# Start of the expert phase re-sequenced: second-half gather and spread, window copies, late gate vectors and their buffers

A Trainium2 kernel in raw Bass, reviewed for correctness before it was run.

## The reference

~~~python
import math
import jax
import jax.numpy as jnp
from jax import lax
import numpy as np
D_MODEL = 1024
BATCH = 1
SEQ = 256
DEPTH = 2
GRID_W = 64
CTX_LEN = 256
N_MIXERS = 2
N_ATTN_LAYERS = (DEPTH + 1) // 2
N_POOL_LAYERS = DEPTH // 2
N_MOD = 6
N_HEADS = 8
HEAD_DIM = 64
V_DIM = 2 * HEAD_DIM
ROPE_THETA = 10000.0
Q_BLOCK = 128
POOL_WINDOWS = (2, 4, 8, 16)
N_POOL_GROUPS = 4
POOL_GROUP_DIM = D_MODEL // N_POOL_GROUPS
N_EXPERTS = 32
N_EXPERT_GROUPS = 4
EXPERTS_PER_GROUP = N_EXPERTS // N_EXPERT_GROUPS
TOP_K = 2
D_EXPERT = D_MODEL // 2
MOE_BLOCK = 256
NORM_EPS = 1e-6
kernel_name = 'hybrid_diffattn_pool_moe_dit'
def rms_norm(x, gain):
    xf = x.astype(jnp.float32)
    y = xf * lax.rsqrt(jnp.mean(xf * xf, axis=-1, keepdims=True) + NORM_EPS)
    return (y * gain.astype(jnp.float32)).astype(x.dtype)
def modulate(h, shift, scale):
    return h * (1 + scale) + shift
def rope_2d_tables(n_tokens, dtype):
    rows = n_tokens // GRID_W
    row = jnp.repeat(jnp.arange(rows, dtype=jnp.float32), GRID_W)
    col = jnp.tile(jnp.arange(GRID_W, dtype=jnp.float32), rows)
    half = HEAD_DIM // 2
    inv_freq = ROPE_THETA ** (-jnp.arange(0, half, 2, dtype=jnp.float32) / half)
    ang_r = row[:, None] * inv_freq
    ang_c = col[:, None] * inv_freq
    ang = jnp.concatenate([ang_r, ang_r, ang_c, ang_c], axis=-1)
    return jnp.cos(ang).astype(dtype), jnp.sin(ang).astype(dtype)
def apply_rope_2d(x, cos, sin):
    x1, x2, x3, x4 = jnp.split(x, 4, axis=-1)
    rot = jnp.concatenate([-x2, x1, -x4, x3], axis=-1)
    return x * cos + rot * sin
def diff_attention(h, hc, w_in, w_out, q_gain, k_gain, lam, lam_init, sub_gain, cos, sin, ctx_out):
    B, L, D = h.shape
    C = hc.shape[1]
    def qk_heads(t, n):
        return t.reshape(B, n, N_HEADS, 2, HEAD_DIM).transpose(0, 2, 3, 1, 4)
    def v_heads(t, n):
        return t.reshape(B, n, N_HEADS, V_DIM).transpose(0, 2, 1, 3)
    q, k, v = jnp.split(h @ w_in, 3, axis=-1)
    q = apply_rope_2d(rms_norm(qk_heads(q, L), q_gain), cos, sin)
    k = apply_rope_2d(rms_norm(qk_heads(k, L), k_gain), cos, sin)
    v = v_heads(v, L)
    kc, vc = jnp.split(hc @ w_in[:, D:], 2, axis=-1)
    kc = rms_norm(qk_heads(kc, C), k_gain)
    vc = v_heads(vc, C)
    k_all = jnp.concatenate([k, kc], axis=3)
    v_all = jnp.concatenate([v, vc], axis=2)
    scale = HEAD_DIM ** -0.5
    def attend(q_blk, keys, vals):
        s = jnp.einsum('bhmqd,bhmkd->bhmqk', q_blk, keys).astype(jnp.float32) * scale
        p = jax.nn.softmax(s, axis=-1)
        w = (p[:, :, 0] - lam * p[:, :, 1]).astype(vals.dtype)
        return jnp.einsum('bhqk,bhkv->bhqv', w, vals)
    def finish(o):
        o = rms_norm(o, sub_gain) * (1 - lam_init)
        return o.reshape(o.shape[0], o.shape[1], N_HEADS * V_DIM) @ w_out
    n_blk = L // Q_BLOCK
    q_blocks = q.reshape(B, N_HEADS, 2, n_blk, Q_BLOCK, HEAD_DIM).transpose(3, 0, 1, 2, 4, 5)
    o = lax.map(lambda qb: attend(qb, k_all, v_all), q_blocks)
    y = finish(o.transpose(1, 0, 3, 2, 4).reshape(B, L, N_HEADS, V_DIM))
    yc = None
    if ctx_out:
        qc = rms_norm(qk_heads(hc @ w_in[:, :D], C), q_gain)
        yc = finish(attend(qc, kc, vc).transpose(0, 2, 1, 3))
    return y, yc
def pool_mixer(h, w_in, w_group, ch_scale, w_out):
    B, L, D = h.shape
    u = h @ w_in
    cs = jnp.concatenate([jnp.zeros((B, 1, D), jnp.float32),
                          jnp.cumsum(u.astype(jnp.float32), axis=1)], axis=1)
    t = jnp.arange(L)
    outs = []
    for g, win in enumerate(POOL_WINDOWS):
        sl = slice(g * POOL_GROUP_DIM, (g + 1) * POOL_GROUP_DIM)
        lo = jnp.maximum(t - win // 2, 0)
        hi = jnp.minimum(t + win // 2, L)
        cs_g = cs[:, :, sl]
        mean = (jnp.take(cs_g, hi, axis=1) - jnp.take(cs_g, lo, axis=1)) / (hi - lo).astype(jnp.float32)[None, :, None]
        d = (mean - u[:, :, sl].astype(jnp.float32)).astype(h.dtype)
        outs.append(d @ w_group[g])
    y = jnp.concatenate(outs, axis=-1) * ch_scale
    return y @ w_out
def route(h_flat, router_w, router_b):
    n = h_flat.shape[0]
    logits = (h_flat @ router_w).astype(jnp.float32) + router_b.astype(jnp.float32)
    probs = jax.nn.softmax(logits, axis=-1).reshape(n, N_EXPERT_GROUPS, EXPERTS_PER_GROUP)
    group_score = lax.top_k(probs, TOP_K)[0].sum(-1)
    g_sel = jnp.argmax(group_score, axis=-1)
    in_group = probs[jnp.arange(n), g_sel]
    vals, idx = lax.top_k(in_group, TOP_K)
    experts = g_sel[:, None] * EXPERTS_PER_GROUP + idx
    gates = vals / jnp.sum(vals, axis=-1, keepdims=True)
    return experts, gates
def moe(h_flat, router_w, router_b, w_gate, w_up, w_down):
    n, d = h_flat.shape
    experts, gates = route(h_flat, router_w, router_b)
    a = n * TOP_K
    flat_e = experts.reshape(-1)
    flat_tok = jnp.repeat(jnp.arange(n, dtype=jnp.int32), TOP_K)
    flat_gate = gates.reshape(-1)
    order = jnp.argsort(flat_e)
    sorted_e = flat_e[order]
    counts = jnp.bincount(flat_e, length=N_EXPERTS)
    padded = (counts + MOE_BLOCK - 1) // MOE_BLOCK * MOE_BLOCK
    start = jnp.cumsum(counts) - counts
    pad_end = jnp.cumsum(padded)
    pad_start = pad_end - padded
    dest = pad_start[sorted_e] + jnp.arange(a) - start[sorted_e]
    n_blocks = -(-a // MOE_BLOCK) + N_EXPERTS
    n_slots = n_blocks * MOE_BLOCK
    slot_tok = jnp.full((n_slots,), n, jnp.int32).at[dest].set(flat_tok[order])
    slot_gate = jnp.zeros((n_slots,), jnp.float32).at[dest].set(flat_gate[order])
    block_start = jnp.arange(n_blocks) * MOE_BLOCK
    block_e = jnp.minimum(jnp.sum(pad_end[None, :] <= block_start[:, None], axis=1), N_EXPERTS - 1)
    h_pad = jnp.concatenate([h_flat, jnp.zeros((1, d), h_flat.dtype)], axis=0)
    xs = h_pad[slot_tok].reshape(n_blocks, MOE_BLOCK, d)
    def expert_block(args):
        xb, e = args
        return (jax.nn.silu(xb @ w_gate[e]) * (xb @ w_up[e])) @ w_down[e]
    ys = lax.map(expert_block, (xs, block_e)).reshape(n_slots, d)
    ys = ys * slot_gate[:, None].astype(ys.dtype)
    return jax.ops.segment_sum(ys, slot_tok, num_segments=n + 1)[:n]
def setup_inputs(seed: int = 0) -> dict:
    key = jax.random.key(seed)
    ks = jax.random.split(key, 26)
    f32 = jnp.float32
    D = D_MODEL
    G = POOL_GROUP_DIM
    def nrm(k, shape, scale):
        return jax.random.normal(k, shape, f32) * scale
    return {
        'x': nrm(ks[0], (BATCH, SEQ, D), 1.0),
        'c': nrm(ks[1], (BATCH, D), 1.0),
        'ctx': nrm(ks[2], (BATCH, CTX_LEN, D), 1.0),
        'c_ctx': nrm(ks[3], (D,), 1.0),
        'ada_w': nrm(ks[4], (DEPTH, D, N_MOD * D), 0.5 * D ** -0.5),
        'ada_b': nrm(ks[5], (DEPTH, N_MOD * D), 0.01),
        'norm1_g': 1.0 + nrm(ks[6], (DEPTH, D), 0.05),
        'norm2_g': 1.0 + nrm(ks[7], (DEPTH, D), 0.05),
        'attn_w_in': nrm(ks[8], (N_ATTN_LAYERS, D, 3 * D), D ** -0.5),
        'attn_w_out': nrm(ks[9], (N_ATTN_LAYERS, N_HEADS * V_DIM, D), (N_HEADS * V_DIM) ** -0.5),
        'attn_q_gain': 1.0 + nrm(ks[10], (N_ATTN_LAYERS, HEAD_DIM), 0.05),
        'attn_k_gain': 1.0 + nrm(ks[11], (N_ATTN_LAYERS, HEAD_DIM), 0.05),
        'attn_lq1': nrm(ks[12], (N_ATTN_LAYERS, HEAD_DIM), 0.1),
        'attn_lk1': nrm(ks[13], (N_ATTN_LAYERS, HEAD_DIM), 0.1),
        'attn_lq2': nrm(ks[14], (N_ATTN_LAYERS, HEAD_DIM), 0.1),
        'attn_lk2': nrm(ks[15], (N_ATTN_LAYERS, HEAD_DIM), 0.1),
        'attn_sub_gain': 1.0 + nrm(ks[16], (N_ATTN_LAYERS, V_DIM), 0.05),
        'pool_w_in': nrm(ks[17], (N_POOL_LAYERS, D, D), D ** -0.5),
        'pool_w_group': nrm(ks[18], (N_POOL_LAYERS, N_POOL_GROUPS, G, G), G ** -0.5),
        'pool_scale': 1.0 + nrm(ks[19], (N_POOL_LAYERS, D), 0.1),
        'pool_w_out': nrm(ks[20], (N_POOL_LAYERS, D, D), D ** -0.5),
        'router_w': nrm(ks[21], (D, N_EXPERTS), D ** -0.5),
        'router_b': nrm(ks[22], (N_EXPERTS,), 0.01),
        'moe_w_gate': nrm(ks[23], (DEPTH, N_EXPERTS, D, D_EXPERT), D ** -0.5),
        'moe_w_up': nrm(ks[24], (DEPTH, N_EXPERTS, D, D_EXPERT), D ** -0.5),
        'moe_w_down': nrm(ks[25], (DEPTH, N_EXPERTS, D_EXPERT, D), D_EXPERT ** -0.5),
    }
def reference(x, c, ctx, c_ctx, ada_w, ada_b, norm1_g, norm2_g,
              attn_w_in, attn_w_out, attn_q_gain, attn_k_gain,
              attn_lq1, attn_lk1, attn_lq2, attn_lk2, attn_sub_gain,
              pool_w_in, pool_w_group, pool_scale, pool_w_out,
              router_w, router_b, moe_w_gate, moe_w_up, moe_w_down):
    B, L, D = x.shape
    cos, sin = rope_2d_tables(L, x.dtype)
    c_act = jax.nn.silu(c)
    cc_act = jax.nn.silu(c_ctx)
    for i in range(DEPTH):
        kind = i % N_MIXERS
        j = i // N_MIXERS
        update_ctx = any(l % N_MIXERS == 0 for l in range(i + 1, DEPTH))
        need_ctx_in = (kind == 0) or update_ctx
        mod = (c_act @ ada_w[i] + ada_b[i])[:, None, :]
        sh1, s1, g1, sh2, s2, g2 = jnp.split(mod, N_MOD, axis=-1)
        h = modulate(rms_norm(x, norm1_g[i]), sh1, s1)
        if need_ctx_in:
            mod_c = cc_act @ ada_w[i] + ada_b[i]
            csh1, cs1, cg1, csh2, cs2, cg2 = jnp.split(mod_c, N_MOD, axis=-1)
            hc = modulate(rms_norm(ctx, norm1_g[i]), csh1, cs1)
        if kind == 0:
            lam_init = 0.8 - 0.6 * math.exp(-0.3 * i)
            f32 = jnp.float32
            lam = (jnp.exp(jnp.sum(attn_lq1[j].astype(f32) * attn_lk1[j].astype(f32)))
                   - jnp.exp(jnp.sum(attn_lq2[j].astype(f32) * attn_lk2[j].astype(f32))) + lam_init)
            y, yc = diff_attention(h, hc, attn_w_in[j], attn_w_out[j], attn_q_gain[j], attn_k_gain[j],
                                   lam, lam_init, attn_sub_gain[j], cos, sin, update_ctx)
        else:
            y = pool_mixer(h, pool_w_in[j], pool_w_group[j], pool_scale[j], pool_w_out[j])
            yc = pool_mixer(hc, pool_w_in[j], pool_w_group[j], pool_scale[j], pool_w_out[j]) if update_ctx else None
        x = x + g1 * y
        h2 = modulate(rms_norm(x, norm2_g[i]), sh2, s2)
        if update_ctx:
            ctx = ctx + cg1 * yc
            h2c = modulate(rms_norm(ctx, norm2_g[i]), csh2, cs2)
            tokens = jnp.concatenate([h2.reshape(-1, D), h2c.reshape(-1, D)], axis=0)
            out = moe(tokens, router_w, router_b, moe_w_gate[i], moe_w_up[i], moe_w_down[i])
            x = x + g2 * out[:B * L].reshape(B, L, D)
            ctx = ctx + cg2 * out[B * L:].reshape(ctx.shape)
        else:
            out = moe(h2.reshape(-1, D), router_w, router_b, moe_w_gate[i], moe_w_up[i], moe_w_down[i])
            x = x + g2 * out.reshape(B, L, D)
    return x
_drawn_inputs = setup_inputs
def setup_inputs(seed=0):
    import zlib
    import numpy as np
    out = dict(_drawn_inputs(seed))
    spreads = {}
    factors = {'attn_q_gain': 5.665, 'attn_lq2': 8.0, 'router_b': 3.139}
    for name, (base, spread) in spreads.items():
        noise = np.random.default_rng([zlib.crc32(name.encode()), seed]).standard_normal(out[name].shape)
        drawn = base * np.exp(spread * noise) if base else spread * noise
        out[name] = jnp.asarray(drawn.astype(out[name].dtype))
    for name, factor in factors.items():
        out[name] = (out[name] * factor).astype(out[name].dtype)
    return out
~~~

## The kernel before

This version passed the check below.

Parts that the change does not touch are left out, as marked.

~~~python
import math
from contextlib import ExitStack
import numpy as np
import concourse.bass as bass
from concourse import mybir
F32 = mybir.dt.float32
BF16 = mybir.dt.bfloat16
F32R = mybir.dt.float32r
I32 = mybir.dt.int32
ALU = mybir.AluOpType
ACT = mybir.ActivationFunctionType
AX = mybir.AxisListType.X
P = 128
D = 1024
KC = D // P
SEQ = 256
NT = SEQ // P
HEADS, HD = 8, 64
EPS = 1e-6
LAM_INIT = 0.8 - 0.6 * math.exp(-0.3 * 0)
SCALE = HD ** -0.5
NE, NG, PER_G = 32, 4, 8
FF = 512
SLOTS = 64
OVER = (2 * SEQ) // (SLOTS + 1)
PAIR = 2 * SLOTS
BODY = 6
TURNS = NE // BODY
HALF = SEQ
WINDOWS = (2, 4, 8, 16)
POOL_ORDER = (6, 7, 4, 5, 2, 3, 0, 1)
PAD = max(WINDOWS) // 2
UP = SEQ + 2 * PAD
C_ID, C_TRI, C_ONES, C_COUNT = 0, 128, 256, 384
C_IOTA = 512
C_STACK = C_IOTA + HALF
C_W4 = C_STACK + 32
C_W32 = C_W4 + 4
C_DELTA = C_W32 + 32
N_CONST = C_DELTA + 32
C_DIAG = N_CONST
N_CONST_D = C_DIAG + 16
V_C, V_N1, V_N2, V_PS, V_SUB, V_ADA = 0, 16, 32, 48, 56, 57
N_VEC = V_ADA + 64
R_QG, R_KG, R_LQ, R_RB = 0, 64, 128, 384
N_ROW = 416
OUT_SCALE = 1 - LAM_INIT
PE_BLOCKS = (0, 1, 9, 10)
ADA_AT = {1: 9, 3: 10}
UNIT_LOADS = ((0, 2, 9), (1, 3, 10), ("k", 4, 5, 6, 7))
LATE = (8, 11)
TURN = {i: n for n, i in enumerate((0, 1, 2, 3, 4, 5, 6, 7, 9, 10, 8, 11))}
COL_PARTS = (0, 1, 3, 4)
SPREAD_PARTS = (3, 4)
SPREAD_COLS = [V_N2, V_N2 + 8] + [V_ADA + 8 * (4 * l + q) for l in range(2) for q in (2, 3)]
# ... lines 56 to 78 left out
def program(nc, x_d, ctx_d, ada_w, ada_b, w_in, w_out, pool_in, pool_grp, pool_out, router_w,
            w_gate, w_up, w_down, vec_d, row_d, const_d, rope_d, inv_n_d, out_d):
    stack = ExitStack()
    with stack:
        def sb(name, n, dt=F32):
            return stack.enter_context(nc.sbuf_tensor(name, [P, n], dt))
        def sem(name):
            return stack.enter_context(nc.semaphore(name))
        ring = sb("ring", 36864)
        X = sb("X", 2048)
        with nc.sbuf_tensor("HI", [P, 2048], F32R) as HI, nc.sbuf_tensor("AFTER_HI", [P, 4096], F32), \
                nc.sbuf_tensor("LO", [P, 2048], F32R) as LO, nc.sbuf_tensor("AFTER_LO", [P, 1536], F32), \
                nc.sbuf_tensor("PICK", [P, 512], F32R) as PICK:
            pass
        KQH = sb("KQH", 10240)
        KT = KQH[:, 0:4096]
        QT = KQH[:, 4096:6144]
        HT = KQH[:, 6144:10240]
        TMP = sb("TMP", 2048)
# ... lines 98 to 105 left out
        PS = stack.enter_context(nc.psum_tensor("PS", [P, 8, 512], F32))
# ... lines 107 to 131 left out
        spread_l = ra[:, 0:768]
        probs = ring[:, work + 1024:work + 3072].rearrange("p (b m n) -> p b m n", b=2, m=2)
        wmix = ring[:, work + 3072:work + 4096].rearrange("p (b n) -> p b n", b=2)
        wT = ring[:, work + 4096:work + 5120].rearrange("p (b c n) -> p b c n", b=2, c=4)
        o_sb = ring[:, work + 5120:work + 6144].rearrange("p (b n) -> p b n", b=8)
        ctx_sb = TMP[:, :].rearrange("p (t d) -> p t d", t=NT)
        hT = HT[:, :].rearrange("p (k t) -> p k t", k=KC)
        oT = HT[:, 2048:4096].rearrange("p (h t) -> p h t", h=HEADS)
        h2T = HT[:, 2048:4096].rearrange("p (k t) -> p k t", k=KC)
        gate_row = [TMP[:, 0:1024], TMP[:, 1024:2048], HT[:, 0:1024], TMP[:, 1024:2048]]
        late_bias = [HT[:, 0:1024], HT[:, 1024:2048]]
        kT = KT[:, :].rearrange("p (h t) -> p h t", h=HEADS)
        qT = QT[:, :].rearrange("p (h t) -> p h t", h=HEADS)
        xa = KQH[:, 0:KC * (SEQ + 1)].rearrange("p (k n) -> p k n", k=KC)
        slot = [ring[:, 12288 * i:12288 * (i + 1)] for i in range(3)]
        gu_w = [s[:, 0:8192].rearrange("p (a k f) -> p a k f", k=KC, a=2) for s in slot]
        dn_w = [s[:, 8192:12288].rearrange("p (c n) -> p c n", c=4) for s in slot]
        dn_rows = [s[:, 8192:12288].rearrange("p (a b n) -> p a b n", a=2, b=2) for s in slot]
        xd0 = 2048
        dense = KQH[:, xd0:xd0 + 4096].rearrange("p (k n) -> p k n", k=KC)
        xhi = HI[:, :].rearrange("p (t d) -> p t d", t=NT)
        xlo = LO[:, :].rearrange("p (t d) -> p t d", t=NT)
        xw = [KT[:, 1024 * b:1024 * b + 512].rearrange("p (k n) -> p k n", k=KC) for b in range(2)]
        res_t = QT[:, 0:512]
        rw = rope_g[:, 0:256].rearrange("p (k e) -> p k e", k=KC)
        part_lg = QT[:, 1792:2048]
        rbias2 = rope_g[:, 256:288]
        x_cols = [x_sb[:, t, :].rearrange("p (q k) -> p k q", k=KC) for t in range(NT)]
        sg = HT[:, 2048:2304].rearrange("p (t n) -> p t n", t=NT)
        t_sb = HT[:, 2560:3072]
        silu_sb = HT[:, 3072:3328]
        h_sb = HT[:, 3328:3584]
        h_pairs = h_sb.rearrange("p (b q) -> p q b", b=2)
        picked = PICK[:, :].rearrange("p (t n) -> p t n", t=NT)
        part = [rope_g[:, 256 * a:256 * a + 256].rearrange("p (t n) -> p t n", t=NT) for a in range(2)]
        part_d = rope_g[:, :].rearrange("p (t n) -> p t n", t=NT)
        y_sb = TMP[:, 0:1024]
        route = sb("route", 20)
        pos, gate, pcur, dpos, dpos2 = (route[:, 4 * i:4 * i + 4] for i in range(5))
# ... lines 171 to 192 left out
        squares_out = HT[:, 2048:3072]
        inv_n = TMP[:, 0:1024].rearrange("p (g t) -> p g t", g=4)
        ss0, ms0 = stat[:, 0:4], stat[:, 4:8]
        ssn, msn = stat[:, 12:14], stat[:, 14:16]
# ... lines 197 to 200 left out
        def ust(b, i, n=1):
            return stat[:, 50 + 10 * b + i:50 + 10 * b + i + n]
        def inv_z(u, m, n=1):
            return stat[:, 2 * (u % 4) + m:2 * (u % 4) + m + n]
        oss, oms = stat[:, 18:34], stat[:, 34:50]
        def col(l, what):
            c = 32 * l + 8 * what
            return cols[:, c:c + 8]
        def gather_bank(half, k):
            b = (6, 7, 3, 2, 7, 3, 2, 6)[k] if half else 4 + k % 4
            return PS[:, b, 0:HALF]
        def score_bank(u):
            return 4 + 2 * (u % 2) if u < 7 else (6, 0, 4)[u % 3]
        def fin_bank(i):
            return 0
        def bias_col(i):
            l, p = divmod(i, 6)
            c = V_ADA + 8 * (4 * l + COL_PARTS.index(p))
            return vec[:, c:c + 8]
        const_in, rows_in, vec_in, x_in, ctx_in = (sem(n) for n in ("const_in", "rows_in", "vec_in", "x_in", "ctx_in"))
        rw_in, bias0_in, bias1_in = sem("rw_in"), sem("bias0_in"), sem("bias1_in")
        late_in = [sem(f"late_in_{half}") for half in range(2)]
        unit_in = [[sem(f"unit_in_{u}_{half}") for half in range(2)] for u in range(3)]
# ... lines 224 to 258 left out
        def _(sp):
            def rows_of(w, c0, n):
                return w.rearrange("(k p) n -> p k n", p=P)[:, :, c0:c0 + n]
            def load_expert(L, e, s, freed=False):
                for part in range(2):
                    if freed:
                        sp.wait_ge((L.gu_half, L.gu_done)[part], e - 2)
                    for a, w in enumerate((w_gate, w_up)):
                        sp.dma_start(gu_w[s][:, a, 4 * part:4 * part + 4, :],
# ... lines 268 to 315 left out
            L = layers[0]
# ... lines 317 to 321 left out
            sp.wait_ge(oT_ready, 4)
            sp.wait_ge(mod_used, 10)
            load_expert(L, 2, 2)
            sp.wait_ge(ada_acc, 13)
            sp.wait_ge(op_done, 4)
            load_expert(L, 1, 1)
            for L in layers:
# ... lines 329 to 333 left out
                if L.l == 0:
                    sp.wait_ge(L.gu_done, 30)
                    sp.wait_ge(L.dn_done, 30)
                    sp.dma_start(pool_w, rows_of(pool_in[0], 0, D)).then_inc(pin_in, 16)
                    sp.dma_start(grp_w, pool_grp[0].rearrange("g (i p) n -> p g i n", p=P)).then_inc(pin_in, 16)
                    sp.wait_ge(L.gu_done, 31)
                    sp.wait_ge(L.dn_done, 31)
                    sp.dma_start(pout_w, rows_of(pool_out[0], 0, D)).then_inc(pout_in, 16)
                sp.wait_ge(L.gu_done, NE)
                sp.wait_ge(L.dn_done, NE)
                sp.wait_ge(routed, L.l + 1)
                n_ov = sp.value_load(ov_info[0:1, OVER:OVER + 1], min_val=0, max_val=OVER)
                with sp.If(n_ov > 0):
                    with sp.Fori(0, OVER) as i:
                        with sp.If(i < n_ov):
                            sp.wait_ge(L.dn_done, NE + i)
                            e = sp.value_load(ov_info[0:1, bass.ds(i, 1)], min_val=0, max_val=NE - 1)
                            s = ov_slot[L.l]
                            sp.dma_start(gu_w[s][:, 0], w_gate[L.l, bass.ds(e, 1)].rearrange("o (p k) f -> p (o k) f", p=P)).then_inc(L.ov_in, 16)
                            sp.dma_start(gu_w[s][:, 1], w_up[L.l, bass.ds(e, 1)].rearrange("o (p k) f -> p (o k) f", p=P)).then_inc(L.ov_in, 16)
                            sp.dma_start(dn_rows[s], w_down[L.l, bass.ds(e, 1)].rearrange("o (a p b) n -> p (o a) b n", a=2, b=2)).then_inc(L.ov_in, 16)
                    sp.wait_ge(L.ov_acc, 1)
                if L.l == 0:
                    L1 = layers[1]
                    sp.wait_ge(L.acc_done, 4)
                    sp.dma_start(TMP[:, 0:1024], inv_n_d[0].partition_broadcast(P)).then_inc(invn_in, 16)
                    load_late(11, 0)
                    load_expert(L1, 0, L1.slot(0))
# ... lines 362 to 369 left out
        def _(pool):
            nc.gpsimd.memset(mhalf[:, :], -0.5).then_inc(pool_consts, 1)
            pool.wait_ge(pool_consts, 1)
            pool.wait_ge(const_in, 32)
            nc.gpsimd.tensor_copy(count_w, const[:, C_TRI:C_TRI + 2 * P]).then_inc(pool_consts, 1)
            def inverse_root(n, ap):
                pool.wait_ge(ms_ready, n + 1)
                nc.gpsimd.tensor_tensor(ap, ap, mhalf[:, 0:ap.shape[1]], ALU.pow).then_inc(pow_done, 1)
            inverse_root(0, ms0[:, 0:2])
            inverse_root(1, ms0[:, 2:4])
            for n in range(6):
                inverse_root(2 + n, msk)
            for g in range(4):
                inverse_root(8 + g, oms[:, 4 * g:4 * g + 4])
            def windows(L):
                def first_of(e):
                    if isinstance(e, int):
                        return pool.value_load(first_slot[0:1, e:e + 1], min_val=0, max_val=SLOTS * e)
                    return pool.value_load(first_slot[0:1, bass.ds(e, 1)], min_val=0, max_val=2 * SEQ)
                def copy_window(slot0, b):
                    return nc.gpsimd.tensor_copy(xw[b], KQH[:, bass.ds(slot0 + xd0, 4096)].rearrange("p (k n) -> p k n", k=KC)[:, :, 0:SLOTS])
                def window(e, b):
                    return copy_window(first_of(e), b)
                pool.wait_ge(L.slots_known, 1)
                firsts = [first_of(e) for e in (1, 2, 3)]
                pool.wait_ge(L.xs_v, 4)
                pool.wait_ge(L.xs_a, 4)
                for e, slot0 in zip((1, 2, 3), firsts):
                    if e == 1:
                        pool.wait_ge(L.xg_done, 2 * KC - 4)
                    if e == 3:
                        pool.wait_ge(L.gu_done, 2)
                    copy_window(slot0, e % 2).then_inc(L.xw_ready, 1)
                pool.wait_ge(L.xs_v, 9)
                pool.wait_ge(L.xs_a, 8)
                with pool.Fori(0, (NE - 4) // 2) as it:
                    for c in range(2):
                        pool.wait_ge(L.gu_done, 2 * it + (3 + c))
                        window(2 * it + (4 + c), c).then_inc(L.xw_ready, 1)
                pool.wait_ge(routed, L.l + 1)
                n_ov = pool.value_load(ov_info[0:1, OVER:OVER + 1], min_val=0, max_val=OVER)
                with pool.If(n_ov > 0):
                    pool.wait_ge(L.gu_done, NE)
                    with pool.Fori(0, OVER) as i:
                        with pool.If(i < n_ov):
                            pool.wait_ge(L.dn_done, NE + i)
                            window(i + NE, 0).then_inc(L.ov_xw, 1)
            for t in range(NT):
                inverse_root(12 + t, msn[:, t:t + 1])
# ... lines 419 to 425 left out
        def _(pe):
            mm, tr = nc.tensor.matmul, nc.tensor.transpose
            def ada_mm(i, u):
                if i == 0:
                    pe.wait_ge(silu_c, 1)
                else:
                    pe.wait_ge(mod_used, TURN[i])
                for half in range(2):
                    pe.wait_ge(unit_in[u][half], 16 * UNIT_LOADS[u].index(i) + 16)
# ... lines 435 to 457 left out
            def fin_start(i):
                pe.wait_ge(ada_acc, 14 + 2 * LATE.index(i) if i in LATE else 2 * (i - 1))
                pe.wait_ge(mod_used, TURN[i])
            def fin_product(i, k):
                acc = acc_of.get(i, modraw)
# ... lines 463 to 474 left out
            def first_blocks(half):
                for i in range(2):
                    if half:
                        pe.wait_ge(mod_used, 1)
                    else:
                        pe.wait_ge(silu_c, 1)
# ... lines 481 to 549 left out
            def scores(u):
# ... lines 551 to 553 left out
                elif u == 7:
                    pe.wait_ge(mod_used, 10)
                else:
                    pe.wait_ge(exp_done, u - 1 if u < 9 else u - 2)
# ... lines 558 to 712 left out
            def combine(L, y, f, done=None):
                pe.wait_ge(L.y_v, y + f + 1)
                for t in range(NT):
                    ins = mm(bank(2 * t + f), t_sb[:, P * t:P * t + P], y_sb[:, 512 * f:512 * f + 512], start=False,
                             stop=done is not None, skip_group_check=True)
                    if done is not None:
                        ins.then_inc(done, 1)
            def second_places(L, k):
                for t in range(NT):
                    gather_high(1, k, t)
                    ins = gather_low(1, k, t)
                ins.then_inc(L.xg_done, 1)
            def turn_hidden(L, e, c, it):
                pe.wait_ge(L.h_ready, e + 1)
                if c % 2:
                    pe.wait_ge(L.sg_ready, 3 * it + (c // 2 + 1))
                transposes(sg if c % 2 else None).then_inc(L.tr_done, 1)
            def gate_up_first(L, e, c, it):
                pe.wait_ge(L.gu_in[L.slot(c)], (2 * it + c // 3) * 32 + 32)
                pe.wait_ge(L.xw_ready, e)
                gate_up(L.slot(c), xw[c % 2], range(4)).then_inc(L.gu_half, 1)
            def gate_up_second(L, e, c, it):
                pe.wait_ge(L.gu2_in[L.slot(c)], (2 * it + c // 3) * 32 + 32)
                gate_up(L.slot(c), xw[c % 2], range(4, KC)).then_inc(L.gu_done, 1)
            def down_product(L, e, c, it):
                pe.wait_ge(L.t_ready, e + 1)
                pe.wait_ge(L.dn_in[L.slot(c)], (2 * it + c // 3) * 16 + 16)
                pe.wait_ge(L.y_v, 2 * e)
                down(L.slot(c)).then_inc(L.dn_done, 1)
            def sum_and_next(L, e, c, it):
# ... lines 743 to 753 left out
            def experts(L):
# ... lines 755 to 764 left out
                for k in range(4):
                    gather_low(0, k, 1).then_inc(L.xg_done, 1)
                for k in range(4, KC):
                    pe.wait_ge(L.xs_a, k - 3)
                    gather_high(0, k, 0)
                    gather_high(0, k, 1)
                    if k == 4:
                        pe.wait_ge(lo_ready, 4 * L.l + 4)
                    gather_low(0, k, 0)
                    gather_low(0, k, 1).then_inc(L.xg_done, 1)
                pe.wait_ge(L.gu_in[L.slot(0)], 32)
                pe.wait_ge(L.xs_v, 1)
                gate_up(L.slot(0), dense, range(4)).then_inc(L.gu_half, 1)
                pe.wait_ge(L.gu2_in[L.slot(0)], 32)
                pe.wait_ge(L.xs_v, 4)
                gate_up(L.slot(0), dense, range(4, KC)).then_inc(L.gu_done, 1)
                pe.wait_ge(L.picked, 4)
                for k in range(4):
                    if k == 3:
                        pe.wait_ge(L.slots_known, 1)
                    second_places(L, k)
                pe.wait_ge(L.h_ready, 1)
                transposes(None).then_inc(L.tr_done, 1)
                pe.wait_ge(L.t_ready, 1)
                pe.wait_ge(L.xs_v, 5)
                pe.wait_ge(L.dn_in[L.slot(0)], 16)
                down(L.slot(0)).then_inc(L.dn_done, 1)
                gate_up_first(L, 1, 1, 0)
                gate_up_second(L, 1, 1, 0)
                pe.wait_ge(L.xs_a, 5)
                second_places(L, 4)
                pe.wait_ge(L.xs_v, 6)
                second_places(L, 5)
                pe.wait_ge(L.xs_a, 6)
                second_places(L, 6)
                pe.wait_ge(L.y_v, 2)
                second_places(L, 7)
                turn_hidden(L, 1, 1, 0)
                pe.wait_ge(L.xs_a, 8)
                down_product(L, 1, 1, 0)
                pe.wait_ge(L.xs_v, 8)
                pe.wait_ge(mod_used, TURN[LATE[L.l]] + 1)
                add_zero(False)
                gate_up_first(L, 2, 2, 0)
                gate_up_second(L, 2, 2, 0)
                sum_and_next(L, 1, 1, 0)
                def pair(e, c, it, down_first=False):
                    turn_hidden(L, e, c, it)
                    if down_first:
                        down_product(L, e, c, it)
                    gate_up_first(L, e + 1, c + 1, it)
                    if not down_first:
                        down_product(L, e, c, it)
                    gate_up_second(L, e + 1, c + 1, it)
                    sum_and_next(L, e, c, it)
                with pe.Fori(0, TURNS - 1) as it:
                    for c in range(3, BODY + 3, 2):
                        pair(BODY * it + c, c, it)
# ... lines 823 to 830 left out
                with pe.If(n_ov > 0):
                    with pe.Fori(0, OVER) as i:
                        with pe.If(i < n_ov):
                            pe.wait_ge(L.ov_xw, i + 1)
                            pe.wait_ge(L.ov_in, 48 * i + 48)
                            gate_up(s, xw[0], range(KC)).then_inc(L.ov_pe, 1)
                            pe.wait_ge(L.ov_dve, 6 * i + 4)
                            transposes(sg).then_inc(L.ov_pe, 1)
# ... lines 839 to 886 left out
        def _(act):
            A = nc.scalar.activation
            act.dma_start(const[:, :], const_d[:, 0:N_CONST]).then_inc(const_in, 16)
            act.dma_start(diag, const_d[:, C_DIAG:C_DIAG + 16]).then_inc(const_in, 16)
            act.dma_start(rows, row_d[0].partition_broadcast(P)).then_inc(rows_in, 16)
            act.dma_start(rope_raw, rope_d.rearrange("p (a t d) -> p a t d", a=2, t=NT)).then_inc(rows_in, 16)
            act.wait_ge(vec_in, 16)
# ... lines 894 to 912 left out
            def mod_copy(i):
                n = PE_BLOCKS.index(i)
                if i >= 1:
                    act.wait_ge(mod_fin, TURN[i])
                for half in range(2):
                    act.wait_ge(mod_mm, 2 * n + half + 1)
                    nc.scalar.copy(modraw[:, 512 * half:512 * half + 512], bank(half)).then_inc(mod_raw, 1)
            first_copies(1)
            act.wait_ge(mod_used, 2)
            for k in range(KC):
                act.wait_ge(xt, KC + k + 1)
# ... lines 924 to 926 left out
            for g, p in ((0, 2), (1, 5)):
                act.dma_start(gate_row[g], ada_b[0, D * p:D * (p + 1)].partition_broadcast(P)).then_inc(bias0_in, 16)
            def kq_copy(m):
                act.wait_ge(kq_tr, m + 1)
# ... lines 931 to 957 left out
                else:
                    if n >= 1:
                        act.wait_ge(qn_ready, n)
                    nc.scalar.copy(raw, src).then_inc(proj_used, 1)
                    act.wait_ge(proj_used, n + 1)
                    nc.scalar.square(sq, raw).then_inc(sq_ready, 1)
                if 2 <= n <= 7:
                    kq_copy(n - 2)
            def load_bias(g, p):
                act.dma_start(late_bias[g][0:1, :], ada_b[1, D * p:D * (p + 1)].partition_broadcast(1)).then_inc(bias1_in, 16)
            load_bias(0, 2)
            def load_router():
                act.dma_start(rw, router_w.rearrange("(p k) e -> p k e", p=P)).then_inc(rw_in, 16)
            load_router()
            exponentials(1)
            def output_copy(u):
                act.wait_ge(pv_done, u + 1)
                if u == 0:
                    act.wait_ge(mod_fin, TURN[7] + 1)
                if u >= 8 and u % 4 == 0:
                    act.wait_ge(o_tr, u // 4 - 1)
# ... lines 979 to 998 left out
            act.wait_ge(oT_ready, 4)
            act.wait_ge(mod_used, 10)
            def square_tokens(n, t):
                act.wait_ge(x_upd, 4 * n + (t + 3 if n == 1 else 2 * t + 2))
# ... lines 1003 to 1005 left out
            def norm_part():
                for k in range(1, KC, 2):
                    act.wait_ge(nt_tr, k + 1)
                    A(xa[:, k, 0:SEQ], PS[:, 4 + k % 4, 0:256], ACT.Identity, scale=col(1, 0)[:, k:k + 1]).then_inc(h2_a, 1)
                for t in range(NT):
                    square_tokens(1, t)
                act.wait_ge(ssn_ready, 4)
            def route_part(L):
# ... lines 1014 to 1028 left out
                high_parts(1)
            def spread(L, half, k):
                act.wait_ge(L.xg_done, KC * half + k + 1)
                A(dense[:, k, HALF * half:HALF * half + HALF], gather_bank(half, k), ACT.Identity,
                  bias=col(L.l, 3)[:, k:k + 1], scale=col(L.l, 2)[:, k:k + 1]).then_inc(L.xs_a, 1)
            def experts(L):
                for k in range(4):
                    spread(L, 0, k)
                act.wait_ge(L.gu_done, 1)
                A(silu_sb, PS[:, 4, 0:256], ACT.Silu).then_inc(L.silu_done, 1)
                spread(L, 1, 1)
                spread(L, 1, 3)
                act.wait_ge(L.tr_done, 1)
                nc.scalar.copy(t_sb[:, 256:512], PS[:, 5, 256:512]).then_inc(L.t_ready, 1)
                def step(e, c, last=False, first=False):
                    if not first:
                        act.wait_ge(L.tr_done, e + 1)
                        a = 256 * (1 - c % 2)
                        nc.scalar.copy(t_sb[:, a:512], PS[:, 5, a:512]).then_inc(L.t_ready, 1)
                    else:
                        act.wait_ge(routed, L.l + 1)
                    if not last:
                        act.wait_ge(L.gu_done, e + 2)
                        act.wait_ge(L.h_ready, e + 1)
                        A(silu_sb, PS[:, 4, 0:256], ACT.Silu).then_inc(L.silu_done, 1)
                step(0, 0, first=True)
                spread(L, 1, 5)
                spread(L, 1, 7)
                with act.Fori(0, TURNS) as it:
                    for c in range(1, BODY + 1):
                        step(BODY * it + c, c)
                step(BODY * TURNS + 1, 1, last=True)
                act.wait_ge(routed, L.l + 1)
                n_ov = act.value_load(ov_info[0:1, OVER:OVER + 1], min_val=0, max_val=OVER)
                with act.If(n_ov > 0):
                    with act.Fori(0, OVER) as i:
                        with act.If(i < n_ov):
                            act.wait_ge(L.ov_pe, 2 * i + 1)
                            A(silu_sb, PS[:, 4, 0:256], ACT.Silu).then_inc(L.ov_act, 1)
                            act.wait_ge(L.ov_pe, 2 * i + 2)
                            nc.scalar.copy(t_sb, bank(5)).then_inc(L.ov_act, 1)
                    act.wait_ge(L.ov_acc, 1)
            route_part(layers[0])
            experts(layers[0])
            norm_part()
            load_router()
            load_bias(1, 5)
            for n, b in enumerate(POOL_ORDER):
                act.wait_ge(up_raw, n + 1)
                u = up[:, n % 2, PAD:PAD + SEQ]
                A(u, u, ACT.Identity, bias=shift_u[:, n:n + 1]).then_inc(up_ready, 1)
            for n, q in enumerate(POOL_ORDER):
                act.wait_ge(y1_done, n + 1)
                A(y1T[:, q, :], PS[:, 4 + n % 4, 0:256], ACT.Identity, scale=vec[:, V_PS + q:V_PS + q + 1]).then_inc(y1_ready, 1)
            route_part(layers[1])
            experts(layers[1])
# ... lines 1085 to 1090 left out
        def _(dve):
            V = nc.vector
# ... lines 1093 to 1129 left out
            V.reduce_sum(lam_s, lt, AX)
            def mod_use(i):
                l, p = divmod(i, 6)
                dve.wait_ge(mod_fin, TURN[i] + 1)
                if i:
                    dve.wait_ge(mod_used, TURN[i])
                if p not in COL_PARTS:
                    g = gate_row[2 * l + (p == 5)]
                    if l:
                        V.tensor_copy(g, bank(fin_bank(i), 2)).then_inc(mod_used, 1)
                    else:
                        dve.wait_ge(bias0_in, 32)
                        V.tensor_tensor(g, bank(fin_bank(i), 2), g, ALU.add).then_inc(mod_used, 1)
                    return
                parts = bank(0, 2).rearrange("p (k j m) -> p k j m", k=KC, j=4)
# ... lines 1145 to 1159 left out
                if q % 2:
                    link(ins)
                    v0 = (V_N1 if q == 1 else V_N2) + 8 * l
                    for m in range(who):
                        to = col(2 if m else l, (1, 0, 3, 2)[q])
                        ins = V.scalar_tensor_tensor(to, nt_tmp[:, 16 + 8 * m:24 + 8 * m], 1.0, vec[:, v0:v0 + 8], ALU.add, ALU.mult)
                ins.then_inc(mod_used, 1)
            def accumulate_late(i, part, weights):
                n = 2 * LATE.index(i) + part
                dve.wait_ge(late_in[part], 16 * LATE.index(i) + 16)
                for k in range(4):
                    c = weights[:, 4 * part + k:4 * part + k + 1]
                    if part == 0 and k == 0:
                        ins = V.tensor_scalar(acc_of[i], late_w[i, part][:, k, :], c, None, ALU.mult)
                    else:
                        ins = V.scalar_tensor_tensor(acc_of[i], late_w[i, part][:, k, :], c, acc_of[i], ALU.mult, ALU.add)
                    if k < 3 or part:
                        link(ins)
                if part:
                    late = LATE.index(i)
                    dve.wait_ge(bias1_in, 16 * late + 16)
                    ins = V.tensor_tensor(acc_of[i][0:1, :], acc_of[i][0:1, :], late_bias[late][0:1, :], ALU.add)
                ins.then_inc(ada_acc, 1)
                dve.wait_ge(ada_acc, 13 + n)
            def accumulate(i, u):
                acc = acc_of.get(i, modraw)
                if i == 3:
                    dve.wait_ge(h_x, 2 * KC)
                elif i == 7:
                    dve.wait_ge(kq_tr, 6)
                elif i >= 3:
                    dve.wait_ge(mod_fin, i if acc_of.get(i - 1, modraw) is acc else i - 1)
                for k in range(KC):
                    if k % 4 == 0:
# ... lines 1194 to 1204 left out
            def first_use(half):
# ... lines 1206 to 1216 left out
                for m in range(2):
                    ins = V.scalar_tensor_tensor(col(2 if m else 0, 0)[:, ks], nt_tmp[:, 16 + 4 * m:20 + 4 * m], 1.0,
                                                 vec[:, V_N1 + 4 * half:V_N1 + 4 * half + 4], ALU.add, ALU.mult)
                ins.then_inc(mod_used, 1)
                dve.wait_ge(mod_used, half + 1)
                for k in range(4 * half, 4 * half + 4):
                    V.tensor_scalar(hT[:, k, 0:256], hT[:, k, 0:256], col(0, 0)[:, k:k + 1], col(0, 1)[:, k:k + 1],
# ... lines 1224 to 1362 left out
            def norm_part():
                for k in range(0, KC, 2):
                    dve.wait_ge(nt_tr, k + 1)
                    V.tensor_scalar(xa[:, k, 0:SEQ], PS[:, 4 + k % 4, 0:256], col(1, 0)[:, k:k + 1], None, ALU.mult).then_inc(h2_v, 1)
                for t in range(NT):
                    mean_square(1, t)
# ... lines 1369 to 1371 left out
            def scaled_inputs(n):
# ... lines 1373 to 1376 left out
                V.tensor_tensor(up[:, n % 2, PAD:PAD + SEQ], PS[:, n % 4, 0:SEQ], root_row, ALU.mult)
                V.tensor_copy(shift_u[:, n:n + 1], PS[:, n % 4, SEQ:SEQ + 1]).then_inc(up_raw, 1)
            def norm_sums(L):
                n = 2 * L.l
# ... lines 1381 to 1461 left out
            def positions(L):
# ... lines 1463 to 1468 left out
                link(V.tensor_tensor(dstart, dcum, cnt, ALU.subtract))
                V.tensor_copy(first_slot[:, 0:NE], dstart).then_inc(L.slots_known, 1)
                V.scalar_tensor_tensor(t, row(C_IOTA, NE), float(SLOTS), ranks, ALU.mult, ALU.add)
                V.tensor_scalar(pd, ranks, SLOTS - 0.5, None, ALU.is_ge)
# ... lines 1473 to 1512 left out
            def choose(n, g, done, count, ready):
# ... lines 1514 to 1520 left out
                V.tensor_tensor(g, part[0][:, :, 0:n], part[1][:, :, 0:n], ALU.add).then_inc(ready, 1)
            def spread_v(L, half, k):
                dve.wait_ge(L.xg_done, KC * half + k + 1)
                V.tensor_scalar(dense[:, k, HALF * half:HALF * half + HALF], gather_bank(half, k),
                                col(L.l, 2)[:, k:k + 1], col(L.l, 3)[:, k:k + 1], ALU.mult, ALU.add).then_inc(L.xs_v, 1)
            def gated_outputs(L, second, f):
                g = gate_row[2 * L.l + 1]
                return V.tensor_tensor(y_sb[64 * second:64 * second + 64, 512 * f:512 * f + 512], PS[64 * f:64 * f + 64, 6, :],
                                       g[64 * f:64 * f + 64, 512 * f:512 * f + 512], ALU.mult)
            def experts(L):
# ... lines 1531 to 1535 left out
                for k in range(4, KC):
                    spread_v(L, 0, k)
                pick(L, dpos2)
                gates()
                positions(L)
                choose(PAIR, sg, L.chosen, 1, L.sg_ready)
                overflow_tiles(L)
                def hidden(n):
                    dve.wait_ge(L.silu_done, n)
                    V.tensor_tensor(h_pairs, silu_sb.rearrange("p (q b) -> p q b", b=2),
                                    PS[:, 4, 256:512].rearrange("p (q b) -> p q b", b=2), ALU.mult).then_inc(L.h_ready, 1)
                spread_v(L, 1, 0)
                hidden(1)
                spread_v(L, 1, 2)
                overflow_slots(L)
                if L.l:
                    mod_use(LATE[L.l])
                    dve.wait_ge(mod_used, TURN[LATE[L.l]] + 1)
                def step(e, c, it, last=False):
                    if c % 2 and not last:
                        V.tensor_scalar(pcur, pcur, -float(PAIR), None, ALU.add).then_inc(L.chosen, 1)
                        g = 3 * it + c // 2
                        dve.wait_ge(L.chosen, 2 * g + 2)
                        dve.wait_ge(L.tr_done, e + 1)
                        choose(PAIR, sg, L.chosen, 2 * g + 3, L.sg_ready)
                    dve.wait_ge(L.dn_done, e + 1)
                    for f in range(2):
                        gated_outputs(L, c % 2, f).then_inc(L.y_v, 1)
                    if not last:
                        hidden(e + 2)
                step(0, 0, 0)
                for k in range(4, KC, 2):
                    spread_v(L, 1, k)
                dve.wait_ge(L.xg_done, 2 * KC)
                V.memset(HT[:, 0:SLOTS], 0.0).then_inc(L.xs_v, 1)
                dve.wait_ge(L.xs_v, 9)
                if L.l == 0:
                    mod_use(LATE[L.l])
                with dve.Fori(0, TURNS) as it:
                    for c in range(1, BODY + 1):
                        step(BODY * it + c, c, it)
                step(BODY * TURNS + 1, 1, TURNS, last=True)
                link(V.tensor_scalar(pcur, pos, -float(NE * SLOTS - SLOTS), None, ALU.add))
                link(V.memset(sg[:, :, SLOTS:PAIR], 0.0))
                n_ov = dve.value_load(ov_info[0:1, OVER:OVER + 1], min_val=0, max_val=OVER)
                with dve.If(n_ov > 0):
                    with dve.Fori(0, OVER) as i:
                        with dve.If(i < n_ov):
                            V.tensor_scalar(pcur, pcur, -float(SLOTS), None, ALU.add).then_inc(L.ov_dve, 1)
                            dve.wait_ge(L.ov_dve, 6 * i + 1)
                            choose(SLOTS, sg[:, :, 0:SLOTS], L.ov_dve, 6 * i + 2, L.ov_dve)
                            dve.wait_ge(L.ov_act, 2 * i + 1)
                            V.tensor_tensor(h_pairs, silu_sb.rearrange("p (q b) -> p q b", b=2),
# ... lines 1589 to 1603 left out
            for turn in range(4):
# ... lines 1605 to 1619 left out
                link(V.tensor_tensor(mean, cur[:, :, PAD:PAD + SEQ], inv_n[:, g].unsqueeze(1).broadcast_to([P, 2, SEQ]), ALU.mult))
                V.tensor_tensor(dT[:, 2 * g:2 * g + 2, :], mean, up[:, :, PAD:PAD + SEQ], ALU.subtract).then_inc(d_ready, 1)
            dve.wait_ge(d_ready, 4)
            router_columns(layers[1], 0)
# ... lines 1624 to 1630 left out
_DIRECT = ["x", "ctx", "ada_w", "ada_b", "attn_w_in", "attn_w_out", "pool_w_in", "pool_w_group", "pool_w_out",
           "router_w", "moe_w_gate", "moe_w_up", "moe_w_down"]
def kernel(**inputs):
# ... lines 1634 to 1647 left out
    args = [nc.dram_tensor(f"in_{n}", v.shape, mybir.dt.from_np(v.dtype), kind="ExternalInput").ap() for n, v in arrays.items()]
    out = nc.dram_tensor("out", (1, SEQ, D), F32, kind="ExternalOutput").ap()
# ... lines 1650 to 1653 left out
~~~

## The change

The change makes the start of each layer's expert phase regular. All eight second-half gathers finish before the first down product is consumed, and the Pool engine copies expert windows only from a complete `dense`. The late modulation vector is taken up at one place for both layers. Its bias rows are loaded straight into the gate buffers, so `late_bias` disappears, and the two window buffers are packed side by side.

~~~diff
--- before.py
+++ after.py
@@ -137,10 +137,9 @@
         ctx_sb = TMP[:, :].rearrange("p (t d) -> p t d", t=NT)
         hT = HT[:, :].rearrange("p (k t) -> p k t", k=KC)
         oT = HT[:, 2048:4096].rearrange("p (h t) -> p h t", h=HEADS)
         h2T = HT[:, 2048:4096].rearrange("p (k t) -> p k t", k=KC)
-        gate_row = [TMP[:, 0:1024], TMP[:, 1024:2048], HT[:, 0:1024], TMP[:, 1024:2048]]
-        late_bias = [HT[:, 0:1024], HT[:, 1024:2048]]
+        gate_row = [TMP[:, 0:1024], TMP[:, 1024:2048], HT[:, 0:1024], HT[:, 1024:2048]]
         kT = KT[:, :].rearrange("p (h t) -> p h t", h=HEADS)
         qT = QT[:, :].rearrange("p (h t) -> p h t", h=HEADS)
         xa = KQH[:, 0:KC * (SEQ + 1)].rearrange("p (k n) -> p k n", k=KC)
         slot = [ring[:, 12288 * i:12288 * (i + 1)] for i in range(3)]
@@ -150,9 +149,9 @@
         xd0 = 2048
         dense = KQH[:, xd0:xd0 + 4096].rearrange("p (k n) -> p k n", k=KC)
         xhi = HI[:, :].rearrange("p (t d) -> p t d", t=NT)
         xlo = LO[:, :].rearrange("p (t d) -> p t d", t=NT)
-        xw = [KT[:, 1024 * b:1024 * b + 512].rearrange("p (k n) -> p k n", k=KC) for b in range(2)]
+        xw = [KT[:, 512 * b:512 * b + 512].rearrange("p (k n) -> p k n", k=KC) for b in range(2)]
         res_t = QT[:, 0:512]
         rw = rope_g[:, 0:256].rearrange("p (k e) -> p k e", k=KC)
         part_lg = QT[:, 1792:2048]
         rbias2 = rope_g[:, 256:288]
@@ -206,9 +205,9 @@
         def col(l, what):
             c = 32 * l + 8 * what
             return cols[:, c:c + 8]
         def gather_bank(half, k):
-            b = (6, 7, 3, 2, 7, 3, 2, 6)[k] if half else 4 + k % 4
+            b = (6, 7, 3, 2)[k % 4] if half else 4 + k % 4
             return PS[:, b, 0:HALF]
         def score_bank(u):
             return 4 + 2 * (u % 2) if u < 7 else (6, 0, 4)[u % 3]
         def fin_bank(i):
@@ -382,31 +381,26 @@
             for g in range(4):
                 inverse_root(8 + g, oms[:, 4 * g:4 * g + 4])
             def windows(L):
                 def first_of(e):
-                    if isinstance(e, int):
-                        return pool.value_load(first_slot[0:1, e:e + 1], min_val=0, max_val=SLOTS * e)
-                    return pool.value_load(first_slot[0:1, bass.ds(e, 1)], min_val=0, max_val=2 * SEQ)
+                    return pool.value_load(first_slot[0:1, e:e + 1] if isinstance(e, int) else first_slot[0:1, bass.ds(e, 1)],
+                                           min_val=0, max_val=2 * SEQ)
                 def copy_window(slot0, b):
                     return nc.gpsimd.tensor_copy(xw[b], KQH[:, bass.ds(slot0 + xd0, 4096)].rearrange("p (k n) -> p k n", k=KC)[:, :, 0:SLOTS])
                 def window(e, b):
                     return copy_window(first_of(e), b)
                 pool.wait_ge(L.slots_known, 1)
-                firsts = [first_of(e) for e in (1, 2, 3)]
-                pool.wait_ge(L.xs_v, 4)
-                pool.wait_ge(L.xs_a, 4)
-                for e, slot0 in zip((1, 2, 3), firsts):
-                    if e == 1:
-                        pool.wait_ge(L.xg_done, 2 * KC - 4)
-                    if e == 3:
-                        pool.wait_ge(L.gu_done, 2)
-                    copy_window(slot0, e % 2).then_inc(L.xw_ready, 1)
+                firsts = [first_of(e) for e in (1, 2)]
                 pool.wait_ge(L.xs_v, 9)
                 pool.wait_ge(L.xs_a, 8)
-                with pool.Fori(0, (NE - 4) // 2) as it:
+                for e, slot0 in zip((1, 2), firsts):
+                    copy_window(slot0, e % 2).then_inc(L.xw_ready, 1)
+                with pool.Fori(0, (NE - 3) // 2) as it:
                     for c in range(2):
-                        pool.wait_ge(L.gu_done, 2 * it + (3 + c))
-                        window(2 * it + (4 + c), c).then_inc(L.xw_ready, 1)
+                        pool.wait_ge(L.gu_done, 2 * it + (2 + c))
+                        window(2 * it + (3 + c), (3 + c) % 2).then_inc(L.xw_ready, 1)
+                pool.wait_ge(L.gu_done, NE - 2)
+                window(NE - 1, (NE - 1) % 2).then_inc(L.xw_ready, 1)
                 pool.wait_ge(routed, L.l + 1)
                 n_ov = pool.value_load(ov_info[0:1, OVER:OVER + 1], min_val=0, max_val=OVER)
                 with pool.If(n_ov > 0):
                     pool.wait_ge(L.gu_done, NE)
@@ -784,28 +778,22 @@
                         pe.wait_ge(L.slots_known, 1)
                     second_places(L, k)
                 pe.wait_ge(L.h_ready, 1)
                 transposes(None).then_inc(L.tr_done, 1)
+                for k in range(4, KC):
+                    pe.wait_ge((L.xs_v, L.xs_a)[k % 2], k // 2 + 3)
+                    second_places(L, k)
                 pe.wait_ge(L.t_ready, 1)
-                pe.wait_ge(L.xs_v, 5)
+                pe.wait_ge(L.xs_v, 7)
                 pe.wait_ge(L.dn_in[L.slot(0)], 16)
                 down(L.slot(0)).then_inc(L.dn_done, 1)
                 gate_up_first(L, 1, 1, 0)
                 gate_up_second(L, 1, 1, 0)
-                pe.wait_ge(L.xs_a, 5)
-                second_places(L, 4)
-                pe.wait_ge(L.xs_v, 6)
-                second_places(L, 5)
-                pe.wait_ge(L.xs_a, 6)
-                second_places(L, 6)
-                pe.wait_ge(L.y_v, 2)
-                second_places(L, 7)
-                turn_hidden(L, 1, 1, 0)
                 pe.wait_ge(L.xs_a, 8)
-                down_product(L, 1, 1, 0)
-                pe.wait_ge(L.xs_v, 8)
                 pe.wait_ge(mod_used, TURN[LATE[L.l]] + 1)
                 add_zero(False)
+                turn_hidden(L, 1, 1, 0)
+                down_product(L, 1, 1, 0)
                 gate_up_first(L, 2, 2, 0)
                 gate_up_second(L, 2, 2, 0)
                 sum_and_next(L, 1, 1, 0)
                 def pair(e, c, it, down_first=False):
@@ -963,10 +951,10 @@
                     nc.scalar.square(sq, raw).then_inc(sq_ready, 1)
                 if 2 <= n <= 7:
                     kq_copy(n - 2)
             def load_bias(g, p):
-                act.dma_start(late_bias[g][0:1, :], ada_b[1, D * p:D * (p + 1)].partition_broadcast(1)).then_inc(bias1_in, 16)
-            load_bias(0, 2)
+                act.dma_start(gate_row[g][0:1, :], ada_b[1, D * p:D * (p + 1)].partition_broadcast(1)).then_inc(bias1_in, 16)
+            load_bias(2, 2)
             def load_router():
                 act.dma_start(rw, router_w.rearrange("(p k) e -> p k e", p=P)).then_inc(rw_in, 16)
             load_router()
             exponentials(1)
@@ -1039,8 +1027,10 @@
                 spread(L, 1, 1)
                 spread(L, 1, 3)
                 act.wait_ge(L.tr_done, 1)
                 nc.scalar.copy(t_sb[:, 256:512], PS[:, 5, 256:512]).then_inc(L.t_ready, 1)
+                for k in range(5, KC, 2):
+                    spread(L, 1, k)
                 def step(e, c, last=False, first=False):
                     if not first:
                         act.wait_ge(L.tr_done, e + 1)
                         a = 256 * (1 - c % 2)
@@ -1051,10 +1041,8 @@
                         act.wait_ge(L.gu_done, e + 2)
                         act.wait_ge(L.h_ready, e + 1)
                         A(silu_sb, PS[:, 4, 0:256], ACT.Silu).then_inc(L.silu_done, 1)
                 step(0, 0, first=True)
-                spread(L, 1, 5)
-                spread(L, 1, 7)
                 with act.Fori(0, TURNS) as it:
                     for c in range(1, BODY + 1):
                         step(BODY * it + c, c)
                 step(BODY * TURNS + 1, 1, last=True)
@@ -1071,9 +1059,9 @@
             route_part(layers[0])
             experts(layers[0])
             norm_part()
             load_router()
-            load_bias(1, 5)
+            load_bias(3, 5)
             for n, b in enumerate(POOL_ORDER):
                 act.wait_ge(up_raw, n + 1)
                 u = up[:, n % 2, PAD:PAD + SEQ]
                 A(u, u, ACT.Identity, bias=shift_u[:, n:n + 1]).then_inc(up_ready, 1)
@@ -1177,9 +1165,9 @@
                         link(ins)
                 if part:
                     late = LATE.index(i)
                     dve.wait_ge(bias1_in, 16 * late + 16)
-                    ins = V.tensor_tensor(acc_of[i][0:1, :], acc_of[i][0:1, :], late_bias[late][0:1, :], ALU.add)
+                    ins = V.tensor_tensor(acc_of[i][0:1, :], acc_of[i][0:1, :], gate_row[2 + late][0:1, :], ALU.add)
                 ins.then_inc(ada_acc, 1)
                 dve.wait_ge(ada_acc, 13 + n)
             def accumulate(i, u):
                 acc = acc_of.get(i, modraw)
@@ -1545,13 +1533,15 @@
                     V.tensor_tensor(h_pairs, silu_sb.rearrange("p (q b) -> p q b", b=2),
                                     PS[:, 4, 256:512].rearrange("p (q b) -> p q b", b=2), ALU.mult).then_inc(L.h_ready, 1)
                 spread_v(L, 1, 0)
                 hidden(1)
-                spread_v(L, 1, 2)
+                for k in range(2, KC, 2):
+                    spread_v(L, 1, k)
                 overflow_slots(L)
-                if L.l:
-                    mod_use(LATE[L.l])
-                    dve.wait_ge(mod_used, TURN[LATE[L.l]] + 1)
+                dve.wait_ge(L.xg_done, 2 * KC)
+                V.memset(HT[:, 0:SLOTS], 0.0).then_inc(L.xs_v, 1)
+                dve.wait_ge(L.xs_v, 9)
+                mod_use(LATE[L.l])
                 def step(e, c, it, last=False):
                     if c % 2 and not last:
                         V.tensor_scalar(pcur, pcur, -float(PAIR), None, ALU.add).then_inc(L.chosen, 1)
                         g = 3 * it + c // 2
@@ -1563,15 +1553,8 @@
                         gated_outputs(L, c % 2, f).then_inc(L.y_v, 1)
                     if not last:
                         hidden(e + 2)
                 step(0, 0, 0)
-                for k in range(4, KC, 2):
-                    spread_v(L, 1, k)
-                dve.wait_ge(L.xg_done, 2 * KC)
-                V.memset(HT[:, 0:SLOTS], 0.0).then_inc(L.xs_v, 1)
-                dve.wait_ge(L.xs_v, 9)
-                if L.l == 0:
-                    mod_use(LATE[L.l])
                 with dve.Fori(0, TURNS) as it:
                     for c in range(1, BODY + 1):
                         step(BODY * it + c, c, it)
                 step(BODY * TURNS + 1, 1, TURNS, last=True)
~~~

## The check

The check is the build for the chip, then a run in the instruction-level simulator with its race detector on. The run must end, and the outputs must be finite and agree with the reference within bounds. The ways it can end:

A. it passes
B. a data race: two accesses to the same memory (SBUF, PSUM or DRAM) that nothing orders, a PSUM bank conflict among them
C. a semaphore race: a wait that different increments can meet, or an increment or clear that is not ordered with a wait and can change what the wait sees
D. deadlock or hang: instructions wait on each other for ever, whether the build finds the cycle, the simulator stops, or the run times out
E. NaN or inf turns up in an output or on the way
F. wrong values: finite, but they differ from the reference by more than the check allows
G. a read of memory that was never written or still holds another tile's data, or an access out of bounds
H. the build refuses the kernel: no space, an operand or instruction that the hardware rules do not allow, or a check of the builder such as low-precision accumulation
I. the chip stops the program with an error

## The review, before the run

**Second-half gather banks.** `gather_bank(1, k)` now cycles through banks 6, 7, 3, 2. PE reuses them under `pe.wait_ge((L.xs_v, L.xs_a)[k % 2], k // 2 + 3)`.
- k=4 (bank 6) needs xs_v 5, the spread of k=0.
- k=5 (bank 7) needs xs_a 5, the spread of k=1.
- k=6 (bank 3) needs xs_v 6, and k=7 (bank 2) needs xs_a 6.

All four match the earlier reader. `down` writes bank 6 after xs_v 7, the spread of k=4. Safe.

**add_zero on the accumulator banks.** The wait on xs_v 8 is gone. However, `mod_used >= TURN+1` comes from a DVE instruction issued after `dve.wait_ge(L.xs_v, 9)`, and xs_a 8 is still waited for. Banks 2 and 3 are therefore drained first. Safe.

**Windows.**
- Pool copies e=1 and e=2, then 14 trips of two (3..30), then 31. That is 31 increments against `wait_ge(L.xw_ready, e)`.
- Window e waits for `gu_done >= e-1`, which frees the buffer of e-2. Buffer parity agrees with `xw[c % 2]`.
- Packed `xw` ends at column 1024, below `dense` at 2048.

**Window tail and HT.** A window passes the end of `dense` only if slot0 > 448. Window 3 waits only for gu_done 2, which no longer follows PE's `mod_used` wait. Windows 1 to 3 can therefore run beside `mod_use(8)` writing HT[0:1024]. With real starts (one to three experts' counts) they do not reach HT. This is harmless by actual address, but the bound was loosened to `2 * SEQ`.

**Deadlock.**
- DVE reaches xs_v 9 once xg_done is 16, which needs only spreads 0 to 3 and the first transposes.
- Pool then gives xw_ready 1, PE runs expert 1's gate/up, and `mod_use` precedes `step(0)`, so PE's `mod_used` wait is met.
- ACT moves spreads 5 and 7 ahead of `step(0)`, whose `gu_done >= 2` comes later.
- The late vector's final product is not in the shown part of PE's `experts`, so it must be issued earlier.

No cycle found.

**Late gate vector, layer 0.** `mod_use(8)` writes gate_row[2] (HT[0:1024]) after the memset of HT[0:64], ordered by the xs_v 9 wait. Expert outputs use gate_row[1], so nothing reads the fresh data soon. Safe.

**Late gate vector, layer 1.** `mod_use(11)` ends in `V.tensor_copy(g, bank(fin_bank(i), 2)).then_inc(mod_used, 1)` with g = gate_row[3] = HT[1024:2048], and returns without waiting. The next DVE work is `step(0, 0, 0)`. It waits `L.dn_done >= 1` and then runs `gated_outputs`, which reads `g = gate_row[2 * L.l + 1]`, the same gate_row[3].

The old code had `dve.wait_ge(mod_used, TURN[LATE[L.l]] + 1)` exactly there for layer 1, and the change drops it. `dn_done` does not replace it. PE issues `down(L.slot(0))` after t_ready 1, xs_v 7 and dn_in, and waits on mod_used only later, before `add_zero`. dn_done 1 can be reached before the copy starts.

The write and read are both on VectorE with no completion wait between them. The Trainium skill's VectorE page says the pipeline drain does not make a same-engine read-after-write safe and that AWS's compiler treats such a pair as needing a semaphore. The kernel follows that rule elsewhere: `link(...)`, the `chosen` wait after `pcur`, and the `ada_acc` wait after each accumulation. The simulator may still compute right numbers, but the race detector should report the pair.

**Other points.** Bias rows keep their old addresses, and the ada_acc and mod_fin chain orders their read before the overwrite. Hidden buffers could in principle share HT[1024:2048] or KT[512:1024]; nothing shown does so during the experts. No dtype or shape changes.

The least trusted place is the hand-over from `mod_use(LATE[L.l])` to `step(0, 0, 0)` in layer 1.

Chances: A 14%, B 75%, C 1%, D 3%, E 1%, F 3%, G 2%, H 1%, I 0%.

Forecast: B

## The result

The version failed with a data race.

~~~text
RaceCondition: Single-core race (core 0)
READ(KQH) without proper synchronization with prior op WRITE(KQH) which is DVE instruction #746, but this READ is only synchronized with DVE instructions through #745.
Prior Instruction I-5288 : DVE TensorCopy wait:S[mod_used]>=11 out=[dt.float32@KQH_set+7168:[[10240, 128], [1, 1024]]] in=[dt.float32@PS_set:[[4096, 128], [1, 1024]]]  update:S[mod_used]++1
Current Instruction I-5290 : DVE TensorTensor wait:S[dn_done1]>=1 out=[dt.float32@TMP_set:[[2048, 64], [1, 512]]] in=[dt.float32@PS_set+3072:[[4096, 64], [1, 512]], dt.float32@KQH_set+7168:[[10240, 64], [1, 512]]] op=AluOpType.mult  update:S[y_v1]++1
~~~

## The repair

A later version passed the same check. Against the failing version:

~~~diff
--- before.py
+++ after.py
@@ -1535,18 +1535,19 @@
                 spread_v(L, 1, 0)
                 hidden(1)
                 for k in range(2, KC, 2):
                     spread_v(L, 1, k)
                 overflow_slots(L)
                 dve.wait_ge(L.xg_done, 2 * KC)
                 V.memset(HT[:, 0:SLOTS], 0.0).then_inc(L.xs_v, 1)
                 dve.wait_ge(L.xs_v, 9)
                 mod_use(LATE[L.l])
+                dve.wait_ge(mod_used, TURN[LATE[L.l]] + 1)
                 def step(e, c, it, last=False):
                     if c % 2 and not last:
                         V.tensor_scalar(pcur, pcur, -float(PAIR), None, ALU.add).then_inc(L.chosen, 1)
                         g = 3 * it + c // 2
                         dve.wait_ge(L.chosen, 2 * g + 2)
                         dve.wait_ge(L.tr_done, e + 1)
                         choose(PAIR, sg, L.chosen, 2 * g + 3, L.sg_ready)
                     dve.wait_ge(L.dn_done, e + 1)
                     for f in range(2):
~~~

## Why

The race is in layer 1, between the copy of the late gate vector and the first use of that vector by the experts.

**The writer.** `LATE = (8, 11)`, so `mod_use(LATE[L.l])` in layer 1 is `mod_use(11)`. `divmod(11, 6)` is (1, 5), and `5` is not in `COL_PARTS`, so g is `gate_row[2 * l + (p == 5)]`, which is `gate_row[3]`. After the change that is `HT[:, 1024:2048]`. HT begins at column 6144 of KQH, so the buffer begins at 7168, the `KQH_set+7168` of the message. `TURN[11]` is 11, which gives the `wait:S[mod_used]>=11` on the copy. The function returns straight after `V.tensor_copy(g, bank(fin_bank(i), 2)).then_inc(mod_used, 1)`.

**The reader.** `step(0, 0, 0)` comes next on DVE. With c = 0 the block under `if c % 2 and not last:` is skipped. What remains is `dve.wait_ge(L.dn_done, e + 1)` with e = 0, then `gated_outputs`. Its factor is `gate_row[2 * L.l + 1]`, again `gate_row[3]`. For f = 0 it reads bank 6 of PSUM (column 3072) and `g[0:64, 0:512]`, which matches the reported TensorTensor waiting `S[dn_done1]>=1`.

**Why nothing orders them.** At this point only `mod_used` reaching 12 tells that the copy has finished. The wait on `dn_done` does not carry that fact. PE issues `down(L.slot(0)).then_inc(L.dn_done, 1)` before its own `pe.wait_ge(mod_used, TURN[LATE[L.l]] + 1)` in code order, so `dn_done` 1 can come before the copy ends.

The last engine instruction before the copy in the DVE code is the memset. Its increment is awaited by `dve.wait_ge(L.xs_v, 9)`. If the detector's count covers engine instructions only, the memset is #745 and the copy #746, which fits the message.

The version before held the missing order. Under `if L.l:` it had both `mod_use(LATE[L.l])` and `dve.wait_ge(mod_used, TURN[LATE[L.l]] + 1)`. The change merged the two layers' calls into one and removed this wait.

Moving `gate_row[3]` from TMP to HT did not cause the fault. In either place the writer and the reader name the same buffer, so dropping the wait would expose the same pair (not run).

**Layer 0 and later reads.** In layer 0 `mod_use(8)` writes `gate_row[2]`, while the experts read `gate_row[1]` in TMP. No such pair exists there. In layer 1 the f = 1 read of the same step is equally unordered. Later steps inherit the order through PE, because `down_product(L, 1, 1, 0)` comes after PE's wait on `mod_used`.

**The repair.** The only added line is `dve.wait_ge(mod_used, TURN[LATE[L.l]] + 1)` directly after `mod_use(LATE[L.l])`. In layer 1 it waits for 12, which the copy's own increment supplies, so both reads follow a finished write. This cures the fault, since it supplies the missing order. It cannot block itself, because the awaited increment belongs to an instruction already issued. In layer 0 it waits for 11 and is not needed for the read in `step(0, 0, 0)`.

The repaired version passed with the new gather banks, packed windows and bias rows unchanged, so none of these is at fault. The failing run does not show whether the outputs would have been wrong.

## On a chip

The Trainium skill's page on VectorE says that the drain does not make a same-engine read-after-write safe and reports stale reads on trn2, so the code has no guarantee on a chip. Its measured `tensor_copy` case reads the tail of a tile and is stale in the last columns written, while the f = 0 read takes the first 512 of 1024, and by the page's model of held instructions the f = 1 read, whose inputs start at partition 64, waits for earlier work. Harm is therefore possible but not shown; no chip run is shown.

## The review in hindsight

The review forecast the right case and named the very pair that the tool reported. The deciding step was to follow `mod_use(11)` to its return, resolve both `gate_row[2 * l + (p == 5)]` and `gate_row[2 * L.l + 1]` to `gate_row[3]`, and notice that the wait removed from under `if L.l:` had stood exactly between them.

It also asked whether `dn_done` could stand in for that wait, and closed the question from PE's code order.

It could have added that c = 0 skips the `choose` block in `step(0, 0, 0)`, so no other wait lies between the copy and the multiply. It could also have noted that only this one step is exposed, since `dn_done` 2 follows PE's wait on `mod_used`.

The doubt about windows running beside the write of `HT[0:1024]` was rightly judged harmless for this check: the repaired version keeps those lines and passed. The remark that `gu_done` 2 "no longer" follows PE's `mod_used` wait is mistaken, since in the version before `gu_done` 2 also came ahead of that wait.

## What to carry to other kernels

When two branches are merged into one call, list the waits that stood beside the call in each branch and find what now does the work of each. A VectorE result read by the next VectorE instruction needs a wait on an increment that cannot come before the writer has finished, or an explicit drain between the two; issue order on the engine is not enough. A wait on another engine's semaphore serves only if the increment in question comes after a wait for the writer, made by that engine or by one that it waited for, so check the first trip separately from the later ones.
